# A change to a kernel

A Trainium2 kernel in Tile. Each change is traced through the code before it is run; then its result is given, and at the end why.

## The inputs

From the reference program:

~~~python
D_MODEL = 1024
BATCH = 1
SEQ = 2048
DEPTH = 1
DEC_BATCH = 1
DEC_SEQ = 64
PAST_LEN = 1024
CHUNK = 64
N_META = 16
EPS = 1e-6
F32 = jnp.float32
SSD_HEADS = 8
SSD_HEAD_DIM = 64
SSD_INNER = SSD_HEADS * SSD_HEAD_DIM
SSD_GROUPS = 2
SSD_STATE = 128
SSD_CONV = 4
SSD_CONV_DIM = SSD_INNER + 2 * SSD_GROUPS * SSD_STATE
SSD_IN = SSD_INNER + SSD_CONV_DIM + SSD_HEADS
RW_HEADS = 8
RW_HEAD_DIM = 64
RW_DIM = RW_HEADS * RW_HEAD_DIM
RW_DECAY_LORA = 64
RW_A_LORA = 64
RW_GATE_LORA = 128
RW_IN = 3 * RW_DIM + RW_DECAY_LORA + RW_A_LORA + RW_GATE_LORA
RW_GN_EPS = 64e-5
HG_HEADS = 4
HG_KEY = 128
HG_VAL = 128
HG_KDIM = HG_HEADS * HG_KEY
HG_VDIM = HG_HEADS * HG_VAL
HG_IN = 2 * HG_KDIM + 2 * HG_VDIM
D_MIX = SSD_INNER + RW_DIM + HG_VDIM
N_IN = SSD_IN + RW_IN + HG_IN
D_FF = -(-8 * D_MODEL // (3 * 256)) * 256
EXP_CLAMP = 60.0
kernel_name = 'hymba_ssd_rwkv7_hgrn2_stream_step'
~~~

The reference program's inputs, by name, type and shape:

~~~text
x_prompt: float32 [1, 2048, 1024]
x_sample: float32 [1, 64, 1024]
state_ssm: float32 [1, 1, 8, 64, 128]
state_conv: float32 [1, 1, 3, 1024]
state_rwkv: float32 [1, 1, 8, 64, 64]
state_shift: float32 [1, 1, 1792]
state_hgrn: float32 [1, 1, 4, 128, 128]
meta_tokens: float32 [16, 1024]
norm1_w: float32 [1, 1024]
w_in: float32 [1, 1024, 5384]
conv_w: float32 [1, 4, 1024]
conv_b: float32 [1, 1024]
dt_bias: float32 [1, 8]
a_log: float32 [1, 8]
d_skip: float32 [1, 8]
ssd_norm_w: float32 [1, 512]
rw_mu: float32 [1, 1792]
rw_w0: float32 [1, 512]
rw_w2: float32 [1, 64, 512]
rw_a0: float32 [1, 512]
rw_a2: float32 [1, 64, 512]
rw_g2: float32 [1, 128, 512]
rw_kk: float32 [1, 512]
rw_ka: float32 [1, 512]
rw_rk: float32 [1, 512]
rw_lnx_w: float32 [1, 512]
rw_lnx_b: float32 [1, 512]
hg_lb_logits: float32 [1, 512]
hg_norm_w: float32 [1, 512]
w_out: float32 [1, 1536, 1024]
norm2_w: float32 [1, 1024]
w_gate: float32 [1, 1024, 2816]
w_up: float32 [1, 1024, 2816]
w_down: float32 [1, 2816, 1024]
final_norm_w: float32 [1024]
~~~

## The kernel

This version passes the check below. Parts that the changes do not touch are left out, as marked.

~~~python
import math
from contextlib import ExitStack
import numpy as np
import concourse.bass as bass
import concourse.tile as tile
from concourse import mybir
F32 = mybir.dt.float32
F32R = mybir.dt.float32r
BF16 = mybir.dt.bfloat16
U8 = mybir.dt.uint8
AF = mybir.ActivationFunctionType
ALU = mybir.AluOpType
PSUM = bass.MemoryType.PSUM
DRAM = bass.MemoryType.DRAM
MUL, ADD, SUB, MAX, MIN = ALU.mult, ALU.add, ALU.subtract, ALU.max, ALU.min
P = 128
D = 1024
KD = D // P
DFF = 2816
NFF = DFF // P
NT = 17
LEN = [80] + [128] * 16
CHUNKS = [[0, 1, 2], [3, 4, 5], [6, 7, 8], [9, 10, 11], [12, 13, 14], [15, 16]]
BLOCKS = [[0, 1], [2, 3], [4, 5]]
EARLY = [[0, 1, 2], [3, 4, 5], [6, 7, 8]]
LATE = [[9, 10, 11, 12], [13, 14, 15, 16]]
SUPER = EARLY + LATE
GB, SB_ = 2, 3
RB, WB = 3, 5
HEAD = 4
EPS = 1e-6
CDEC = math.exp(-0.5)
CF = 2
GKS = 1
GLO = 3
URB = 6
RWX, HSX, HSD = 1.08, 1.03, 6.0
COL = 1 / 2360
AHEAD = 4
KOUT = [8, 9, 10, 11, 0, 1, 2, 3, 4, 5, 6, 7]
DB, UB = 1, 5
DSTEP = (-1, 2, 6, 9)
FW = 3
NH = 4
SWITCH = 18
PRE = 3
TAIL = 4
CW = 384
Z0, XBC0, DT0, RW0, HG0 = 0, 512, 1536, 1544, 3336
_CV = {}
_n = 0
for _name, _w in (
    ("convw", 32), ("convb", 8), ("ssdw", 4), ("mu", 14),
    ("kk", 4), ("ka", 4), ("rk", 4), ("lnw", 4), ("lnb", 4), ("lbl", 4), ("hgw", 4),
    ("shift0", 14), ("conv0", 24), ("wa0", 8), ("vmask", 1), ("smask", 1),
):
    _CV[_name] = (_n, _n + _w)
    _n += _w
NCV = _n
NCB = 24
def _bc(ap, dim, n):
    u = ap.unsqueeze(dim)
    shape = list(u.shape)
    shape[dim] = n
    return u.broadcast_to(shape)
def body(tc, A, O, blocks=None, supers=None, dbg=None):
    nc = tc.nc
    V, S, G, T = nc.vector, nc.scalar, nc.gpsimd, nc.tensor
    sbs = BLOCKS if blocks is None else blocks
    supers = SUPER if supers is None else supers
    last_tile = CHUNKS[sbs[-1][-1]][-1]
    es = ExitStack()
    def pool(st, name, bufs=1, **kw):
        return st.enter_context(tc.tile_pool(name=name, bufs=bufs, **kw))
# ... lines 75 to 79 left out
    def mk(p, shape, dt=F32, tag=None, bufs=None):
        uid[0] += 1
        kw = {} if bufs is None else {"bufs": bufs}
        return p.tile(list(shape), dt, tag=tag, name=f"{tag}_{uid[0]}", **kw)
    def const(name, shape, dt=F32, p=None):
        return (p or mc).tile(list(shape), dt, tag=name, name=name)
    def cload(name, shape, src=None, p=None):
        t = const(name, shape, p=p)
        nc.sync.dma_start(t, A[name] if src is None else src)
        return t
    def mm(out, lhsT, rhs, start, stop, more=False):
        return T.matmul(out, lhsT, rhs, start=start, stop=stop, skip_group_check=more)
    def in_turn(ins):
        for a, b in zip(ins, ins[1:]):
            tc.add_manual_dep(b.ins, a.ins.name, mybir.DependencyInfo(
                mybir.DependencyClass.NoSync, mybir.DependencyReason.DATA), reason="in turn")
    flat = lambda ap: ap.rearrange("p a b -> p (a b)")
    by = lambda ap, n: ap.rearrange("p (a b) -> p a b", b=n)
    h64 = lambda ap: by(ap, 64)
    ring = pool(es, "ring")
    gps = pool(es, "gps", space=PSUM)
    mx = pool(stA, "mx", side="right")
    mps = pool(stA, "mps", space=PSUM)
    dtp = pool(stA, "dtp", side="right")
    dst = mk(dtp, [P, CW], tag="dst", bufs=1)
    stG = ExitStack()
    gp = pool(stG, "gp")
    def x_rows(t):
        if t == 0:
            return [(A["x_sample"], 0, 64), (A["meta"], 64, 16)]
        return [(A["x_prompt"][(t - 1) * P:t * P, :], 0, P)]
    def fetch(tiles):
        xs = []
        for t in tiles:
            xt = mk(gp, [P, D], tag="x", bufs=3)
            for src, r0, n in x_rows(t):
                nc.sync.dma_start(xt[r0:r0 + n], src)
            xs.append(xt)
        return xs
    def norm_rows(p, name, tag="nw"):
        w = mk(p, [P, D], tag=tag, bufs=1)
        nc.sync.dma_start(w, A[name].partition_broadcast(P))
        return w
    x0 = fetch(CHUNKS[sbs[0][0]][:1])
    nw1 = norm_rows(gp, "norm1")
    ident = cload("ident", [P, P], p=cst)
    cv = cload("cvec", [P, NCV])
    cb = cload("cbc", [P, NCB], A["cbc"].partition_broadcast(P))
    c = lambda n: cv[:, _CV[n][0]:_CV[n][1]]
    b4 = lambda ap: _bc(ap, 2, P)
    half = const("half", [P, 8], p=cst)
    G.memset(half, -0.5)
    epsk = const("epsk", [P, 1])
    G.memset(epsk, 1e-12)
    rmask = const("rmask", [P, 8, 64], BF16)
    G.memset(rmask, 1.0)
    G.memset(rmask[:, :, 0:1], 0.0)
    Pt = const("Pt", [P, 8, 65])
    G.memset(Pt[:, :, 0:1], 1.0)
    TT = const("TT", [P, 8, 64])
    G.memset(TT, 0.0)
    carry, scarry = const("carry", [P, 14]), const("scarry", [P, 14])
    ccarry, sccarry = const("ccarry", [P, 8, 3]), const("sccarry", [P, 8, 3])
    lb, oml, tmp4, mx4 = (const(n, [P, 4]) for n in ("lb", "oml", "tmp4", "mx4"))
    V.tensor_copy(mx4, c("lbl"))
    V.tensor_tensor(tmp4, c("lbl"), mx4, SUB)
    S.activation(tmp4, tmp4, AF.Exp)
    V.reciprocal(mx4, tmp4)
    V.tensor_tensor(tmp4, tmp4, mx4, MUL)
    V.tensor_tensor(lb, tmp4, tmp4, SUB)
    V.tensor_scalar(oml, lb, -1.0, 1.0, MUL, ADD)
    nea = const("nea", [P, 8])
    S.activation(nea, cb[:, 8:16], AF.Exp)
    V.tensor_scalar(nea, nea, -1.0, None, MUL)
    omu = const("omu", [P, 14])
    V.tensor_scalar(omu, c("mu"), -1.0, 1.0, MUL, ADD)
    cwh = const("cwh", [P, 40])
    V.tensor_scalar(cwh, cv[:, _CV["convw"][0]:_CV["convb"][1]], 0.5, None, MUL)
    kah = const("kah", [P, 4])
    V.tensor_scalar(kah, c("ka"), 0.5, None, MUL)
    wab = const("wab", [P, 8])
    V.tensor_scalar(wab, c("wa0"), 0.5, None, MUL)
    hgwh = const("hgwh", [P, 4])
    V.tensor_scalar(hgwh, c("hgw"), 0.5, None, MUL)
    NG = {"rw": 14, "hg": 20, "ss": 12}
    scr = {(g, ci): dram.tile([P, len(CHUNKS[ci]), n, P], F32, tag=f"{g}{ci}", name=f"{g}{ci}")
           for g, n in NG.items() for ci in range(len(CHUNKS))}
    cscr = [dram.tile([len(ts), 8, P], F32, tag=f"cu{ci}", name=f"cu{ci}") for ci, ts in enumerate(CHUNKS)]
    yscr = [[dram.tile([P, 4, P], F32, tag=f"y{k}_{t}", name=f"y{k}_{t}") for t in range(NT)] for k in range(3)]
    where = {t: (ci, j) for ci, ts in enumerate(CHUNKS) for j, t in enumerate(ts)}
    gbank = lambda: mk(gps, [P, 512], tag="g", bufs=4)
    units = [0]
    split = {}
    def load_unit(src):
        key = str(src)
        wt = mk(ring, [P, 2, 512], F32, tag="w", bufs=WB)
        hi, lo = wt[:, 0].bitcast(F32R), wt[:, 1].bitcast(F32R)
# ... lines 177 to 180 left out
        nc.sync.dma_start(raw, src)
        S.activation(hi, raw, AF.Copy)
        units[0] += 1
        (G if units[0] % 4 < GLO else V).tensor_tensor(lo, raw, wt[:, 0], SUB)
        d = split[key] = dram.tile([P, 2, 512], F32, tag=f"w{units[0]}", name=f"w{units[0]}")
        nc.sync.dma_start(d, wt)
        return hi, lo
    def inv_rms(p, ss, n, w, mult, eps):
        V.tensor_scalar(ss[:n], ss[:n], mult, eps, MUL, ADD)
        rs = mk(p, [P, w], tag=f"rs{w}", bufs=2)
        G.tensor_tensor(rs[:n], ss[:n], half[:n, 0:w], ALU.pow)
        return rs
    def rms_scaled(p, xt, n, wbc, hs, dump=None):
        ss = mk(p, [P, 1], tag="ss", bufs=2)
        if dump is not None:
            S.activation(dump, by(xt[:n], P), AF.Square, accum_out=ss[:n])
        else:
            s2 = mk(p, [P, 2], tag="s2", bufs=2)
            for k4 in range(2):
                S.activation(hs[k4][:n], xt[:n, k4 * 512:k4 * 512 + 512], AF.Square, accum_out=s2[:n, k4:k4 + 1])
            V.tensor_tensor(ss[:n], s2[:n, 0:1], s2[:n, 1:2], ADD)
        rs = inv_rms(p, ss, n, 1, 1.0 / D, EPS)
        for k4 in range(2):
            cs = slice(k4 * 512, k4 * 512 + 512)
            V.scalar_tensor_tensor(hs[k4][:n], xt[:n, cs], rs[:n], wbc[:n, cs], MUL, MUL)
    def transposed(h, k4, n, hi, lo, col, bank):
        pt = by(bank(), P)
        for k in range(4):
            T.transpose(pt[:, k, :n], h[:n, k * P:(k + 1) * P], ident[:n, :n])
        ho, lw = (x[:, 4 * k4:4 * k4 + 4, col:col + n] for x in (hi, lo))
        S.activation(ho, pt[:, :, :n], AF.Copy)
        V.tensor_tensor(lw, pt[:, :, :n], ho.bitcast(F32), SUB)
    def gemm_cm(w, hTs):
        banks = [gbank() for _ in hTs]
        for k0 in range(0, KD, 4):
            hi, lo = load_unit(w[:, k0 * P:(k0 + 4) * P])
            for ps, ((hhi, hlo), n) in zip(banks, hTs):
                for k in range(k0, k0 + 4):
                    wh, wl = (x[:, (k - k0) * P:(k - k0 + 1) * P] for x in (hi, lo))
                    mm(ps[:, :n], wh, hhi[:, k, :n], k == 0, False)
                    mm(ps[:, :n], wh, hlo[:, k, :n], False, False)
                    mm(ps[:, :n], wl, hhi[:, k, :n], False, k == KD - 1)
                yield 12 * n * COL
        return banks
    def gemm_tm(w, hT, tiles):
        banks = [gbank() for _ in tiles]
        for k in range(KD):
            wh, wl = load_unit(w[k * P:(k + 1) * P, :])
            for ps, (o, n) in zip(banks, tiles):
                a, l = (x[:, k, o:o + n] for x in hT)
                mm(ps[:n], a, wh, k == 0, False)
                mm(ps[:n], a, wl, False, False)
                mm(ps[:n], l, wh, False, k == KD - 1)
            yield 3 * len(tiles) * 512 * COL
        return banks
    def gemm_dt(w, hTs):
        banks = [gbank() for _ in hTs]
        raw = mk(ring, [P, 512], tag="raw", bufs=RB)
        nc.sync.dma_start(raw[:, :8 * KD], w)
        wt = by(mk(ring, [P, 2, 512], F32, tag="w", bufs=WB)[:, 0, :16 * KD].bitcast(F32R), 16)
        wr = by(raw[:, :8 * KD], 8)
        S.activation(wt[:, :, 0:8], wr, AF.Copy)
        V.tensor_tensor(wt[:, :, 8:16], wr, wt[:, :, 0:8].bitcast(F32), SUB)
        for ps, ((hhi, hlo), n) in zip(banks, hTs):
            for k in range(KD):
                mm(ps[:16, :n], wt[:, k], hhi[:, k, :n], k == 0, False)
                mm(ps[:16, :n], wt[:, k], hlo[:, k, :n], False, k == KD - 1)
            yield 16 * n * COL
        return banks
    class Chunk:
        def __init__(self, ci):
            self.ci, self.tiles = ci, CHUNKS[ci]
            self.lens = [LEN[t] for t in self.tiles]
            self.N = sum(self.lens)
            self.nt = len(self.tiles)
            self.offs = [sum(self.lens[:i]) for i in range(self.nt)]
            self.first = self.tiles[0] == 0
        def fetch(self):
            self.x = fetch(self.tiles)
        def load(self):
            hi, lo = self.hT = [mk(gp, [P, KD, CW], F32R, tag=tag, bufs=2) for tag in ("hhi", "hlo")]
            hs = [(xt[:, :512], xt[:, 512:]) for xt in self.x]
            for j, n in enumerate(self.lens):
                o = self.offs[j]
                rms_scaled(gp, self.x[j], n, nw1, hs[j], hi[:n, :, o:o + P])
                yield 0.0
                for k4 in range(2):
                    transposed(hs[j][k4], k4, n, hi, lo, o, gbank)
                    yield 0.5
        def store(self, g, ct, st):
            d = scr[g, self.ci]
            if self.first:
                nc.sync.dma_start(d[:, 0, ct, 0:80], st[:, 0:80])
                nc.sync.dma_start(d[:, 1:, ct, :], by(st[:, 80:self.N], P))
            else:
                nc.sync.dma_start(d[:, :, ct, :], by(st[:, :self.N], P))
        def stage(self):
            return mk(gp, [P, CW], tag="stage", bufs=SB_)
        def rw(self, ct, ps):
            N = self.N
            raw = mk(gp, [P, CW + 8], tag="graw", bufs=GB)
            st = self.stage()
            S.activation(st[:, :N], ps[:, :N], AF.Copy, scale=omu[:, ct:ct + 1])
            if self.first:
                G.tensor_copy(raw[:, 0:1], c("shift0")[:, ct:ct + 1])
                G.memset(raw[:, 65:66], 0.0)
                S.activation(raw[:, 1:65], ps[:, 0:64], AF.Copy)
# ... lines 288 to 300 left out
        def hg(self, ct, ps):
            N = self.N
# ... lines 303 to 318 left out
        def rows(self, g, s0, w, fn):
            banks = yield from gemm_tm(w, self.hT, list(zip(self.offs, self.lens)))
            for j, (n, ps) in enumerate(zip(self.lens, banks)):
                for hf in range(2):
                    st = self.stage()[:, :256]
                    if n < P:
                        G.memset(st[64:], 0.0)
                    fn(st[:n], ps[:n, 256 * hf:256 * hf + 256])
                    nc.sync.dma_start(scr[g, self.ci][:, j, s0 + 2 * hf:s0 + 2 * hf + 2, :], by(st, P))
        def v(self):
            return self.rows("hg", 8, A["w_v"], lambda st, ps: S.activation(st, ps, AF.Copy))
        def z(self):
            def gate(st, ps):
                S.activation(st, ps, AF.Tanh, scale=0.5)
                V.scalar_tensor_tensor(st, st, 1.0, ps, ADD, MUL)
            return self.rows("ss", 8, A["w_z"], gate)
        def xb(self, ct, ps):
            N = self.N
            raw = mk(gp, [P, CW + 8], tag="graw", bufs=GB)
            if self.first:
                M = N + 3
                G.tensor_copy(raw[:, 0:3], by(c("conv0"), 3)[:, ct, :])
# ... lines 341 to 344 left out
            else:
                M = N
# ... lines 347 to 364 left out
        def dt(self, ps):
# ... lines 366 to 398 left out
            V.scalar_tensor_tensor(res[:, 0, :nt], pl, 2.0, dx, MUL, ADD)
            if self.first:
                V.tensor_scalar(res[:, 0, 0], res[:, 0, 0], c("vmask"), None, MUL)
            la = res[:, 1]
            V.tensor_tensor(la[:, :nt], res[:, 0, :nt], _bc(nea, 1, nt), MUL)
            j0 = 1 if self.first else 0
            yield
            p1 = gbank()[:, 0:72].rearrange("p (a j h) -> p a j h", a=3, h=8)
            mm(flat(p1[:, 0, j0:nt]), triu, flat(la[:, j0:nt]), True, True)
            mm(flat(p1[:, 1, j0:nt]), ones, flat(la[:, j0:nt]), True, True)
            if self.first:
                mm(p1[:, 0, 0], triu0, la[:, 0], True, True)
                mm(p1[:, 1, 0], blk1, la[:, 0], True, True)
                mm(p1[:, 2, 0], ones[0:64, :], la[0:64, 0], True, True)
            cu = mk(dtp, [P, 3, 8], tag="cu", bufs=4)
            ex = mk(dtp, [P, 3, 3, 8], tag="ex", bufs=4)
            V.tensor_copy(cu[:, :nt], p1[:, 0, :nt])
            V.tensor_copy(ex[:, 0, :nt], p1[:, 0, :nt])
            V.tensor_tensor(ex[:, 1, :nt], p1[:, 1, :nt], cu[:, :nt], SUB)
            V.tensor_copy(ex[:, 2, j0:nt], p1[:, 1, j0:nt])
            if self.first:
                V.tensor_copy(ex[:, 2, 0], p1[:, 2, 0])
            S.activation(ex[:, :, :nt], ex[:, :, :nt], AF.Exp)
            if self.first:
                V.tensor_scalar(ex[:, 0, 0], ex[:, 0, 0], c("smask"), None, MUL)
            yield
            pt = gbank()
            for j in range(nt):
                T.transpose(pt[:8, j * P:(j + 1) * P], cu[:, j], ident)
            S.activation(st[:8, :nt * P], pt[:8, :nt * P], AF.Copy)
            nc.sync.dma_start(cscr[self.ci].rearrange("j h i -> h j i"), by(st[:8, :nt * P], P))
            self.dtres, self.cu, self.ex = res, cu, ex
    chunk = {ci: Chunk(ci) for ci in sum(sbs, [])}
    first = chunk[sbs[0][0]]
    first.x = x0 + fetch(first.tiles[1:])
    def g1(cis, fn, w, cts, after=None):
        for ct in cts:
            banks = yield from gemm_cm(w[ct], [(chunk[ci].hT, chunk[ci].N) for ci in cis])
            for ci, ps in zip(cis, banks):
                getattr(chunk[ci], fn)(ct, ps)
            if after:
                after(ct)
    CB_ = 2
    cbank = lambda: mk(mps, [P, 512], tag="c", bufs=CB_)
    hbank = lambda: mk(mps, [P, 512], tag="h", bufs=1)
    ur = lambda: mk(mx, [P, 512], tag="ur", bufs=URB)
    us = lambda: mk(mx, [P, 512], tag="us", bufs=UB)
    b4k = lambda: mk(mx, [P, 1024], tag="b4k", bufs=3)
    def head_sums(x, y, s):
        V.tensor_tensor(s, x, y, MUL)
        hi, lo = ur().bitcast(F32R), ur().bitcast(F32R)
        S.activation(hi, s, AF.Copy)
        V.tensor_tensor(lo, s, hi.bitcast(F32), SUB)
        yield 2.0
        ps = cbank()
        mm(ps, blk1r, hi, True, False)
        mm(ps, blk1r, lo, False, True)
        return ps
    def rw_mixer(t):
        ci, j = where[t]
        n = LEN[t]
        rin = mk(mx, [P, 14, P], tag="rin", bufs=1)
        if t == 0:
            G.memset(rin[:, :, 80:], 0.0)
# ... lines 463 to 466 left out
        sg = mk(mx, [P, P], tag="sg", bufs=1)
# ... lines 468 to 485 left out
        S.activation(cum, cum, AF.Exp, scale=CDEC)
# ... lines 487 to 492 left out
        S.activation(flat(kp), pss, AF.Ln, bias=epsk)
        S.activation(flat(kp), flat(kp), AF.Exp, scale=-0.5)
# ... lines 495 to 509 left out
        BK = b4k().rearrange("p (a b c) -> p a b c", b=2, c=64)
# ... lines 511 to 513 left out
        L = mk(mx, [P, 2, 8, P], tag="L", bufs=1)
# ... lines 515 to 527 left out
        psc = dram.tile([2, 2, 8, 32, 32], F32, tag="psc", name=f"psc{t}", bufs=2)
# ... lines 529 to 550 left out
        Z = b4k().rearrange("p (c h q) -> p c h q", c=2, q=64)
# ... lines 552 to 565 left out
        psx = dram.tile([32, 32, 32], F32, tag="psx", name=f"psx{t}", bufs=2)
# ... lines 567 to 572 left out
        XA, XT = ur(), ur()
# ... lines 574 to 577 left out
        py = cbank()
# ... lines 579 to 596 left out
        before = []
        for cc in range(2):
# ... lines 599 to 611 left out
            RH = ur()
# ... lines 613 to 643 left out
        streams.append(Stream(rw_tail(t, po, sg, bv), RWX))
    def rw_tail(t, po, sg, bv):
        of = ur()
        os_ = h64(of)
# ... lines 648 to 654 left out
        rs, rs2 = mk(mx, [P, 8], tag="rs8", bufs=1), mk(mx, [P, 8], tag="rs8b", bufs=1)
# ... lines 656 to 674 left out
        ci, j = where[t]
# ... lines 676 to 765 left out
        ss = mk(mx, [P, 4], tag="hss", bufs=1)
# ... lines 767 to 770 left out
        rs = inv_rms(mx, ss, P, 4, 1.0 / P, EPS)
# ... lines 772 to 797 left out
        ci, j = where[t]
# ... lines 799 to 817 left out
        S.activation(dec, dec, AF.Exp, scale=-1.0)
# ... lines 819 to 872 left out
        ss = sm("sss", 2)
        for g in range(2):
            S.activation(yi[:, g * 256:(g + 1) * 256], yb[:, g * 256:(g + 1) * 256], AF.Square, accum_out=ss[:, g:g + 1])
        rs = inv_rms(mx, ss, P, 2, 1.0 / 256, 4 * EPS)
# ... lines 877 to 886 left out
    def hs_mixer(t):
        live = [hg_mixer(t), ss_mixer(t)]
        while live:
            live = [g for g in live if next(g, g) is not g]
            yield HSD
# ... lines 892 to 894 left out
    class Stream:
        def __init__(self, gen, scale):
            self.gen, self.scale, self.t, self.live = gen, scale, now[0], True
        def step(self):
            d = next(self.gen, None)
            if d is None:
                self.live = False
            else:
                self.t = max(self.t, now[0] - 1.0) + d * self.scale
    def mixers(kind, fn):
        for t in range(last_tile + 1):
            while t not in ready[kind]:
                yield 0.5
            yield from fn(t)
    def weave(*gens):
        gens = list(gens)
        while gens:
            for g in list(gens):
                d = next(g, None)
                if d is None:
                    gens.remove(g)
                else:
                    yield d
    def flow(gen):
        for cost in gen:
            now[0] += cost
            for s in list(streams):
                while s.live and s.t <= now[0]:
                    s.step()
            streams[:] = [s for s in streams if s.live]
    def drain(keys):
        while not all(k in done for k in keys):
            for s in list(streams):
                s.step()
            streams[:] = [s for s in streams if s.live]
    ALLY = lambda tiles: [(k, t) for k in range(3) for t in tiles]
    RWA = 64
    flow(first.load())
    triu = cload("triu", [P, P])
    triu0 = cload("triu0", [P, P])
    wa2 = cload("wa2", [P, 512])
    g2 = cload("g2", [P, 512])
    hgm = const("hgm", [P, 6, P], U8)
    raw8 = by(mk(mx, [P, 1024], tag="b4k", bufs=3), P)
    nc.sync.dma_start(raw8[:, 0:6], A["hgmask"])
    nc.sync.dma_start(raw8[:, 6], A["blk1"])
    G.memset(raw8[:, 7], 1.0)
    V.tensor_copy(hgm, raw8[:, 0:6])
    xinit = const("xinit", [P, 8, 32], U8)
    raw_ = mk(mx, [P, 1024], tag="b4k", bufs=3)
    rawx = by(raw_[:, 0:256], 32)
    nc.sync.dma_start(rawx, A["xinit"])
    V.tensor_copy(xinit, rawx)
    rwmask = const("rwmask", [P, P], BF16)
    nc.sync.dma_start(raw_[:, 256:384], A["rwmask"])
    V.tensor_copy(rwmask, raw_[:, 256:384])
    blk1r, onesr = const("blk1r", [P, P], F32R), const("onesr", [P, P], F32R)
    V.tensor_copy(blk1r, raw8[:, 6])
    V.tensor_copy(onesr, raw8[:, 7])
    blk1, ones = blk1r.bitcast(F32), onesr.bitcast(F32)
    Shg, Sss = const("Shg", [P, 4, P]), const("Sss", [P, 512])
    Srw = mk(mx, [P, 4, P], tag="Srw", bufs=3)
    state = [Srw]
    G.memset(Srw, 0.0)
    for e in range(2):
        nc.sync.dma_start(Srw[64 * e:64 * e + 64, :, 64 * e:64 * e + 64], A["rw_s0"][64 * e:64 * e + 64])
    nc.sync.dma_start(Shg, A["hg_s0"])
    nc.sync.dma_start(Sss, A["ss_s0"])
    def projection():
        for si, sb in enumerate(sbs):
            tiles = sum([CHUNKS[ci] for ci in sb], [])
            head = (lambda ci: chunk[ci].v()) if si else (lambda ci: g1([ci], "rw", A["w_rw"], range(HEAD)))
            yield from head(sb[0])
            for ci in sb[1:]:
                if si == 0:
                    chunk[ci].fetch()
                yield from chunk[ci].load()
                yield from head(ci)
            yield from g1(sb, "rw", A["w_rw"], range(0 if si else HEAD, 14))
            ready["rw"] += tiles
            banks = yield from gemm_dt(A["w_dt"], [(chunk[ci].hT, chunk[ci].N) for ci in sb])
            dts = [chunk[ci].dt(ps) for ci, ps in zip(sb, banks)]
            def after(ct):
                if ct in DSTEP:
                    for d in dts:
                        next(d, None)
            after(-1)
            yield from g1(sb, "hg", A["w_hg"], range(12), after)
            yield from g1(sb, "xb", A["w_xb"], range(8))
            nxt = sbs[si + 1] if si + 1 < len(sbs) else []
            if nxt:
                chunk[nxt[0]].fetch()
            if si == 0:
                for ci in sb:
# ... lines 989 to 995 left out
            ready["hs"] += tiles
# ... lines 997 to 1005 left out
    if dbg is not None:
        drain(ALLY(range(last_tile + 1)))
        for k in range(3):
            for ci in sum(sbs, []):
                for t in CHUNKS[ci]:
                    nc.sync.dma_start(dbg["y"][k, t], yscr[k][t])
    def squares(p, xt, n, hf, s2):
        dump = mk(p, [P, 512], tag="w2k", bufs=4)
        S.activation(dump[:n], xt[:, hf * 512:hf * 512 + 512], AF.Square, accum_out=s2[:n, hf:hf + 1])
    def final_norm(p, xt, t, n, fw, queue, s2=None):
        ss = mk(p, [P, 1], tag="ss", bufs=2)
        if s2 is None:
            s2 = mk(p, [P, 2], tag="s2", bufs=2)
            squares(p, xt, n, 0, s2)
        squares(p, xt, n, 1, s2)
        V.tensor_tensor(ss[:n], s2[:n, 0:1], s2[:n, 1:2], ADD)
        rs = inv_rms(p, ss, n, 1, 1.0 / D, EPS)
        for hf in range(2):
            cs = slice(hf * 512, hf * 512 + 512)
            V.scalar_tensor_tensor(xt[:, cs], xt[:, cs], rs[:n], fw[:n, cs], MUL, MUL)
            queue.dma_start(O["y_prompt"][(t - 1) * P:t * P, cs] if t else O["y_sample"][:, cs], xt[:, cs])
    class Ffn:
        def __init__(self, fp, tiles):
            self.fp, self.tiles, self.W = fp, tiles, FW * P
            self.due = None
            self.nt = len(tiles)
            self.lens = [P if t else 64 for t in tiles]
            self.N = sum(self.lens)
            self.offs = [sum(self.lens[:i]) for i in range(self.nt)]
        def w2k(self):
            return mk(self.fp, [P, 512], tag="w2k", bufs=4)
        def hl(self, p, tag, n, bufs=1):
            return [mk(p, [P, n, self.W], F32R, tag=tag + x, bufs=bufs) for x in ("hi", "lo")]
        def rows(self, m, hl, k0, yr=None):
            for i, t in enumerate(self.tiles):
                yr = yr or mk(self.fp, [P, 4, P], tag="yr", bufs=2)
                nc.sync.dma_start(yr, yscr[m][t])
                hi, lo = (x[:, k0:k0 + 4, i * P:i * P + P] for x in hl)
                S.activation(hi, yr, AF.Copy)
                V.tensor_tensor(lo, yr, hi.bitcast(F32), SUB)
                yr = None
        def start(self):
            yr = mk(self.fp, [P, 4, P], tag="yr", bufs=2)
            self.y3 = self.hl(self.fp, "y3", 4)
            self.rows(2, self.y3, 0, yr)
# ... lines 1051 to 1060 left out
            def scaled(i):
                hs[i] = self.w2k(), self.w2k()
                rms_scaled(fp, acc[:, i, :], self.lens[i], nw, hs[i])
            def add(i):
                n = self.lens[i]
                V.tensor_tensor(acc[:n, i, cs], banks[i][:n], acc[:n, i, cs], ADD)
            def mms(i, k, wh, wl):
                yh, yl = (ya[0][:, k], ya[1][:, k]) if k < 8 else (y3[0][:, k - 8], y3[1][:, k - 8])
                ti = slice(i * P, i * P + P)
                mm(banks[i], yh[:, ti], wh, k == KOUT[0], False)
                mm(banks[i], yh[:, ti], wl, False, False)
                mm(banks[i], yl[:, ti], wh, False, k == KOUT[-1])
# ... lines 1073 to 1098 left out
        def ffn(self, fa, fb):
            NS = slice(0, self.N)
# ... lines 1101 to 1115 left out
        def rest(self):
            f0, mhi, mlo = self.due
            fw = norm_rows(self.fp, "fw")
            wds = [self.down_units(f0, hf) for hf in range(2)]
            for i in range(self.nt):
                for hf in range(2):
                    self.down_tile(i, hf, mhi, mlo, wds[hf])
                    yield 3 * CF * 512 * COL
                self.final(i, fw)
        def down(self, f0, mhi, mlo):
            for hf in range(2):
                wds = self.down_units(f0, hf)
                for i in range(self.nt):
                    self.down_tile(i, hf, mhi, mlo, wds)
                    yield 3 * CF * 512 * COL
        def down_units(self, f0, hf):
            return [load_unit(A["w_down"][f * P:(f + 1) * P, hf * 512:hf * 512 + 512]) for f in range(f0, f0 + CF)]
        def down_tile(self, i, hf, mhi, mlo, wds):
            o, n, cs = self.offs[i], self.lens[i], slice(hf * 512, hf * 512 + 512)
            ps = gbank()
            for f, (hi, lo) in enumerate(wds):
                a, l = mhi[:, f, o:o + P], mlo[:, f, o:o + P]
                mm(ps, a, hi, f == 0, False)
                mm(ps, a, lo, False, False)
                mm(ps, l, hi, False, f == CF - 1)
            V.tensor_tensor(self.acc[:n, i, cs], ps[:n], self.acc[:n, i, cs], ADD)
        def final(self, i, fw):
            t, n = self.tiles[i], self.lens[i]
            final_norm(self.fp, self.acc[:n, i, :], t, n, fw, G)
    if supers:
# ... lines 1146 to 1165 left out
        def t_sums(key, q, queue):
            def ld(n):
                r = mk(ring, [P, 512], tag="raw", bufs=RB)
                queue.dma_start(r, q[n])
                return r
            def st(n, r):
                d = tdram[key, n] = dram.tile([P, 512], F32, tag=f"{key}{n}", name=f"{key}{n}")
                G.dma_start(d, r)
# ... lines 1174 to 1184 left out
        def quarters(key, kk):
            if key in ("w_gate", "w_up"):
                return [A[key][2 * kk + f][:, h * 512:h * 512 + 512] for h in range(2) for f in range(2)]
            if key == "wo":
                k = kk // 2 * 4 + kk % 2
                return [A["w_out"][d, k + 2 * h] for h in range(2) for d in range(2)]
            return [A["w_down"][(2 * kk + h) * P:(2 * kk + h + 1) * P, d * 512:d * 512 + 512] for h in range(2) for d in range(2)]
        def prep_sums():
            for key, kks in (("wo", (4, 5, 0, 1, 2, 3)), ("w_gate", range(PRE)), ("w_up", range(PRE))):
                for kk in kks:
                    t_sums(f"{key}{kk}", quarters(key, kk), nc.sync)
                    yield 35.0
        def parts(raw):
            wt = mk(ring, [P, 2, 512], F32, tag="w", bufs=WB)
            hi, lo = wt[:, 0].bitcast(F32R), wt[:, 1].bitcast(F32R)
            S.activation(hi, raw, AF.Copy)
            V.tensor_tensor(lo, raw, wt[:, 0], SUB)
            return hi, lo
        def b_part(key, kk, n):
            if n[0] == "b":
                return load_unit(quarters(key, kk)[("b11", "b12", "b21", "b22").index(n)])
            raw = mk(ring, [P, 512], tag="raw", bufs=RB)
            nc.sync.dma_start(raw, tdram[f"{key}{kk}", n])
            return parts(raw)
        PRODS = [("a11", "b11", 0, True, (0, 0)), ("s3", "t3", 1, True, (1, 1)), ("s2", "t2", 0, False, (1, 0)),
# ... lines 1210 to 1219 left out
                def mms(j, kk, op, wu):
                    (ah, al), (wh, wl) = op, wu
                    js = slice(j * P, j * P + P)
                    mm(ps[j], ah[:, js], wh, fresh and kk == order[0], False, not fresh)
                    mm(ps[j], ah[:, js], wl, False, False, not fresh)
                    mm(ps[j], al[:, js], wh, False, kk == order[-1], not fresh)
# ... lines 1226 to 1247 left out
        def op_tile(tag="op"):
            if tag == "op":
                opn[0] += 1
                p, tag, bufs = (lq, "op", 3) if opn[0] % 4 else (lqx, "opx", 1)
            else:
                p, bufs = lqa, 3
            o = mk(p, [P, 2, 4, 512], F32, tag=tag, bufs=bufs)
            return o[:, 0].bitcast(F32R), o[:, 1].bitcast(F32R)
        def to_parts(hi, lo, src):
            S.activation(hi, src, AF.Copy)
            V.tensor_tensor(lo, src, hi.bitcast(F32), SUB)
        tile_of = lambda h, j: LATE[h][j]
        xs2 = [[dram.tile([P, D], F32, tag=f"xs{h}{j}", name=f"xs{h}{j}") for j in range(NH)] for h in range(2)]
# ... lines 1261 to 1279 left out
        lo_ = pool(stO, "lo", reuse_waits="tile")
# ... lines 1281 to 1288 left out
        hs = {}
# ... lines 1290 to 1308 left out
        def scaled(h, j):
            hs[h, j] = [mk(lo_, [P, 512], tag="w2k", bufs=4) for _ in range(2)]
            rms_scaled(lo_, acc[h][j], P, nw, hs[h, j])
            G.dma_start(xs2[h][j], acc[h][j])
        def turned(h, j, k4):
            pt = by(ybank(), P)
            for k in range(4):
                T.transpose(pt[:, k, :], hs[h, j][k4][:, k * P:(k + 1) * P], ident)
            return pt
        hop = {}
        def second_rows(a):
            if a == "s1":
                for j in range(2):
                    scaled(1, j)
# ... lines 1323 to 1358 left out
        msc = {(n, g): dram.tile([P, 4, 512], F32, tag=f"m{n}{g}", name=f"m{n}{g}") for n, *_ in PRODS for g in range(3)}
        def columns(key, i):
            q = dict(zip(("b11", "b12", "b21", "b22"), quarters(key, i)))
            raw = {}
            if i >= PRE:
# ... lines 1364 to 1371 left out
                raw = {"t3": b22, "t1": b12, "t2": b11, "t4": b21}
            def prod(ps, a, b, first=True):
                hi, lo = parts(raw[b]) if b in raw else b_part(key, i, b)
                ah, al = hop[a]
                for k in range(4):
                    wh, wl = (x[:, k * P:(k + 1) * P] for x in (hi, lo))
                    mm(ps, wh, ah[:, k], first and k == 0, False, not first)
                    mm(ps, wh, al[:, k], False, False, not first)
                    mm(ps, wl, ah[:, k], False, k == 3, not first)
            def copy(tag, ps, bufs):
                r = mk(lc if tag[1] == "2" else lp, [P, 512], tag=tag, bufs=bufs)
                with tc.high_priority() if i < PRE else ExitStack():
                    S.activation(r, ps, AF.Copy)
                return r
            add = lambda r, ps: V.tensor_tensor(r, ps, r, ADD)
            pre = i < PRE
            def second(first):
                nonlocal x, c21, c22
                if first:
                    y = xbank() if pre else ybank()
                    prod(y, "a22", "t4")
                    c21 = copy("c21", y, 6)
                else:
                    x = xbank()
                    prod(x, "s1", "t1")
                    c22 = copy("c22", x, 4)
# ... lines 1398 to 1423 left out
            def __init__(self, i):
                self.i, self.gens, self.out = i, [columns("w_gate", i), columns("w_up", i)], [None, None]
            def step(self):
                for n, g in enumerate(self.gens):
                    try:
                        next(g)
                    except StopIteration as e:
                        self.out[n] = e.value
# ... lines 1432 to 1464 left out
        def m_group(name, kks):
            n = len(kks)
            hi, lo = op_tile()
            for a in range(0, n, 2):
                w = min(2, n - a)
                raw = mk(lm, [P, 2, 512], tag="mraw", bufs=3)
                nc.sync.dma_start(raw[:, :w], msc[name, kks[0] // 4][:, a:a + w])
                to_parts(hi[:, a:a + w], lo[:, a:a + w], raw[:, :w])
            return [(hi[:, i], lo[:, i]) for i in range(n)]
        ahead_ = m_group("a11", range(4))
        sq = [mk(l2, [P, 2], tag="sq", bufs=NH) for _ in range(NH)]
        def rows_done(a):
            for j in range(NH):
                if a == "s1":
                    final_norm(l2, acc[1][j], tile_of(1, j), P, fw, G)
                elif a == "a12":
                    squares(l2, acc[0][j], P, 0, sq[j])
# ... lines 1482 to 1492 left out
        stA.close()
    es.close()
def _chan(a):
    a = a.reshape(-1, a.shape[-1] // P, P)
    return a.transpose(2, 0, 1).reshape(P, -1)
def _cm_units(w, cols):
    w = w[:, cols[0]:cols[1]]
    n = w.shape[1] // P
    return np.ascontiguousarray(w.reshape(KD, P, n, P).transpose(2, 1, 0, 3).reshape(n, P, KD * P))
def _tm_units(w, ku, kt=KD):
    n = w.shape[1]
    return np.ascontiguousarray(w.reshape(kt // ku, ku, P, n).transpose(0, 2, 1, 3).reshape(kt // ku, P, ku * n))
def prep(inp):
    g = {k: np.asarray(v) for k, v in inp.items()}
    f4 = np.float32
    A = {}
    w = g["w_in"][0]
    A["x_prompt"] = g["x_prompt"][0]
    A["x_sample"] = g["x_sample"][0]
    A["meta"] = g["meta_tokens"]
    A["w_rw"] = _cm_units(w, (RW0, RW0 + 1792))
    A["w_hg"] = np.concatenate([_cm_units(w, (HG0, HG0 + 1024)), _cm_units(w, (HG0 + 1536, HG0 + 2048))])
    A["w_v"] = w[:, HG0 + 1024:HG0 + 1536]
    A["w_xb"] = _cm_units(w, (XBC0, XBC0 + 1024))
    A["w_z"] = w[:, Z0:Z0 + 512]
    A["w_dt"] = w[:, DT0:DT0 + 8].reshape(KD, P, 8).transpose(1, 0, 2).reshape(P, KD * 8)
    wo = g["w_out"][0]
    A["w_out"] = np.stack([wo[:, 512 * i:512 * i + 512].reshape(12, P, 512) for i in range(2)])
    A["w_gate"] = _cm_units(g["w_gate"][0], (0, DFF))
    A["w_up"] = _cm_units(g["w_up"][0], (0, DFF))
    A["w_down"] = g["w_down"][0]
    A["fw"] = g["final_norm_w"].reshape(1, D)
    A["norm1"], A["norm2"] = g["norm1_w"].reshape(1, D), g["norm2_w"].reshape(1, D)
    rowi = np.arange(P)
    vec = {
        "convw": g["conv_w"][0], "convb": g["conv_b"],
        "ssdw": g["ssd_norm_w"], "mu": g["rw_mu"], "kk": g["rw_kk"], "ka": g["rw_ka"], "rk": g["rw_rk"],
        "lnw": g["rw_lnx_w"], "lnb": g["rw_lnx_b"], "lbl": g["hg_lb_logits"], "hgw": g["hg_norm_w"],
        "shift0": g["state_shift"][0],
    }
    cols = [_chan(vec[n]) if n in vec else None for n in _CV]
    names = list(_CV)
    cols[names.index("conv0")] = g["state_conv"][0, 0].reshape(3, 8, P).transpose(2, 1, 0).reshape(P, 24)
    cols[names.index("wa0")] = np.concatenate([_chan(g["rw_w0"]), _chan(g["rw_a0"])], axis=1)
    cols[names.index("vmask")] = (rowi < 80).astype(f4).reshape(P, 1)
    cols[names.index("smask")] = (rowi < 64).astype(f4).reshape(P, 1)
    A["cvec"] = np.concatenate(cols, axis=1)
    A["cbc"] = np.concatenate([g["dt_bias"][0], g["a_log"][0], g["d_skip"][0]]).reshape(1, NCB)
    A["wa2"] = np.concatenate([g["rw_w2"][0], g["rw_a2"][0]], axis=0)
    A["g2"] = g["rw_g2"][0]
    A["rw_s0"] = g["state_rwkv"][0, 0].reshape(4, 2, 64, 64).transpose(1, 3, 0, 2).reshape(P, 4, 64)
    A["hg_s0"] = g["state_hgrn"][0, 0].transpose(1, 0, 2)
    A["ss_s0"] = g["state_ssm"][0, 0].transpose(2, 0, 1).reshape(P, 512)
    A["ident"] = np.eye(P, dtype=f4)
    s, t = rowi[:, None], rowi[None, :]
    A["rwmask"] = np.where(t >= 64, (t % 64) > (s % 64), (t % 64) >= (s % 64)).astype(f4)
    A["triu"] = (t >= s).astype(f4)
    A["triu0"] = ((t >= s) & (t // 64 == s // 64)).astype(f4)
    A["blk1"] = (t // 64 == s // 64).astype(f4)
    A["xinit"] = (4 * np.arange(8)[None, :, None] + (rowi // 32)[:, None, None] == np.arange(32)[None, None, :]).astype(f4)
    hm = [((s // (2 * b) == t // (2 * b)) & (s // b % 2 == 0) & (t // b % 2 == 1)) for b in (1, 2, 4, 8, 16, 32, 64)]
    hm = [hm[0], hm[1] & (s % 2 == 0), hm[1] & (s % 2 == 1), hm[2], hm[3] | hm[4] | hm[5] | hm[6], hm[3] | hm[4] | hm[5]]
    A["hgmask"] = np.stack(hm, axis=1).astype(f4)
    return {k: np.ascontiguousarray(v) for k, v in A.items()}
OUTS = {
    "y_prompt": (2048, D), "y_sample": (64, D),
# ... lines 1559 to 1561 left out
def post(r):
    def states(p):
        ssm = r[p + "_ssm"].reshape(P, 8, 64).transpose(1, 2, 0)
        conv = r[p + "_conv"].transpose(2, 1, 0).reshape(3, 1024)
        rw = r[p + "_rwkv"].reshape(2, 64, 4, 64).transpose(2, 0, 3, 1).reshape(8, 64, 64)
        sh = r[p + "_shift"].transpose(1, 0).reshape(1792)
        return tuple(np.ascontiguousarray(a)[None, None] for a in (ssm, conv, rw, sh, r[p + "_hgrn"]))
    return (r["y_prompt"][None], r["y_sample"][None]) + states("p") + states("s")
def kernel(**inputs):
    import concourse.bacc as _bacc
    from concourse.bass_utils import run_bass_kernel_spmd as _run
    arrays = prep(inputs)
    nc = _bacc.Bacc("TRN2", target_bir_lowering=False, num_devices=1)
    A = {n: nc.dram_tensor("in_" + n, a.shape, mybir.dt.from_np(a.dtype), kind="ExternalInput").ap()
         for n, a in arrays.items()}
    O = {n: nc.dram_tensor("out_" + n, s, F32, kind="ExternalOutput").ap() for n, s in OUTS.items()}
    with tile.TileContext(nc, schedule_with_timeline_sim=True) as tc:
        body(tc, A, O)
    r = _run(nc, [{"in_" + n: a for n, a in arrays.items()}], core_ids=[0])
    return post({n: r.results[0]["out_" + n] for n in OUTS})
~~~

## The check

Each version is built for the chip and then run in the instruction-level simulator with its race detector on. The run must end, and the outputs must be finite and agree with the reference within bounds. A version can fail by a data race, a semaphore race, a deadlock, NaN or inf, wrong values, a read of memory that it has not written, or a refusal by the build. The simulator fills memory that was never written with NaN and refuses most reads of bytes that still belong to an earlier tile. Tile gives a tile its slot at its first write; tiles of one tag take their slots in the order in which the code first writes them, while other ready work may be reordered; a deadlock over slots is found when the kernel is built.

## Change 1, to the kernel above

~~~diff
--- before.py
+++ after.py
@@ -52,7 +52,7 @@
 for _name, _w in (
     ("convw", 32), ("convb", 8), ("ssdw", 4), ("mu", 14),
     ("kk", 4), ("ka", 4), ("rk", 4), ("lnw", 4), ("lnb", 4), ("lbl", 4), ("hgw", 4),
-    ("shift0", 14), ("conv0", 24), ("wa0", 8), ("vmask", 1), ("smask", 1),
+    ("shift0", 14), ("conv0", 24), ("wa0", 8), ("vmask", 1), ("smask", 1), ("norm1", 8),
 ):
     _CV[_name] = (_n, _n + _w)
     _n += _w
@@ -108,20 +108,30 @@
         if t == 0:
             return [(A["x_sample"], 0, 64), (A["meta"], 64, 16)]
         return [(A["x_prompt"][(t - 1) * P:t * P, :], 0, P)]
-    def fetch(tiles):
-        xs = []
-        for t in tiles:
-            xt = mk(gp, [P, D], tag="x", bufs=3)
+    def squares_of(tiles, buf):
+        ss = mk(gp, [P, 4], tag="xss", bufs=2)
+        if tiles[0] == 0:
+            G.memset(ss, 1.0)
+        for j, t in enumerate(tiles):
+            xt = buf()
             for src, r0, n in x_rows(t):
                 nc.sync.dma_start(xt[r0:r0 + n], src)
-            xs.append(xt)
-        return xs
+            xt = xt[:LEN[t]]
+            S.activation(xt, xt, AF.Square, accum_out=ss[:LEN[t], j:j + 1])
+        return ss
+    def turned_rows(ci):
+        xT = mk(gp, [P, KD, CW], tag="xT", bufs=1)
+        n = sum(LEN[t] for t in CHUNKS[ci])
+        for k in range(0, KD, 4):
+            nc.sync.dma_start(xT[:, k:k + 4, :n], A[f"xt{ci}"][:, k:k + 4])
+        return xT
     def norm_rows(p, name, tag="nw"):
         w = mk(p, [P, D], tag=tag, bufs=1)
         nc.sync.dma_start(w, A[name].partition_broadcast(P))
         return w
-    x0 = fetch(CHUNKS[sbs[0][0]][:1])
-    nw1 = norm_rows(gp, "norm1")
+    c0 = sbs[0][0]
+    ss0 = squares_of(CHUNKS[c0], lambda: mk(mx, [P, 1024], tag="b4k", bufs=3))
+    xT0 = turned_rows(c0)
     ident = cload("ident", [P, P], p=cst)
     cv = cload("cvec", [P, NCV])
     cb = cload("cbc", [P, NCB], A["cbc"].partition_broadcast(P))
@@ -256,17 +266,29 @@
             self.offs = [sum(self.lens[:i]) for i in range(self.nt)]
             self.first = self.tiles[0] == 0
         def fetch(self):
-            self.x = fetch(self.tiles)
+            self.ss = squares_of(self.tiles, lambda: mk(gp, [P, D], tag="xq", bufs=1))
+            self.xT = turned_rows(self.ci)
         def load(self):
             hi, lo = self.hT = [mk(gp, [P, KD, CW], F32R, tag=tag, bufs=2) for tag in ("hhi", "hlo")]
-            hs = [(xt[:, :512], xt[:, 512:]) for xt in self.x]
+            N, xT, ss = self.N, self.xT, self.ss
+            V.tensor_scalar(ss, ss, 1.0 / D, EPS, MUL, ADD)
+            rs = mk(gp, [P, 4], tag="xrs", bufs=2)
+            G.tensor_tensor(rs, ss, half[:, 0:4], ALU.pow)
+            dg, rb = by(self.stage(), P), self.stage()
             for j, n in enumerate(self.lens):
-                o = self.offs[j]
-                rms_scaled(gp, self.x[j], n, nw1, hs[j], hi[:n, :, o:o + P])
-                yield 0.0
-                for k4 in range(2):
-                    transposed(hs[j][k4], k4, n, hi, lo, o, gbank)
-                    yield 0.5
+                V.tensor_scalar(dg[:n, j, :n], ident[:n, :n], rs[:n, j:j + 1], None, MUL)
+            yield 1.0
+            ps = gbank()
+            for j, n in enumerate(self.lens):
+                mm(ps[:, self.offs[j]:self.offs[j] + n], ones[:n], dg[:n, j, :n], True, True)
+            S.activation(rb[:, :N], ps[:, :N], AF.Copy)
+            yield 1.0
+            for k in range(0, KD, 2):
+                for i in (k, k + 1):
+                    V.scalar_tensor_tensor(xT[:, i, :N], xT[:, i, :N], c("norm1")[:, i:i + 1], rb[:, :N], MUL, MUL)
+                S.activation(hi[:, k:k + 2, :N], xT[:, k:k + 2, :N], AF.Copy)
+                V.tensor_tensor(lo[:, k:k + 2, :N], xT[:, k:k + 2, :N], hi[:, k:k + 2, :N].bitcast(F32), SUB)
+                yield 1.0
         def store(self, g, ct, st):
             d = scr[g, self.ci]
             if self.first:
@@ -430,7 +452,7 @@
             self.dtres, self.cu, self.ex = res, cu, ex
     chunk = {ci: Chunk(ci) for ci in sum(sbs, [])}
     first = chunk[sbs[0][0]]
-    first.x = x0 + fetch(first.tiles[1:])
+    first.ss, first.xT = ss0, xT0
     def g1(cis, fn, w, cts, after=None):
         for ct in cts:
             banks = yield from gemm_cm(w[ct], [(chunk[ci].hT, chunk[ci].N) for ci in cis])
@@ -929,6 +951,11 @@
             streams[:] = [s for s in streams if s.live]
     ALLY = lambda tiles: [(k, t) for k in range(3) for t in tiles]
     RWA = 64
+    onesr = const("onesr", [P, P], F32R)
+    one_ = mk(mx, [P, P], tag="sg", bufs=1)
+    G.memset(one_, 1.0)
+    V.tensor_copy(onesr, one_)
+    ones = onesr.bitcast(F32)
     flow(first.load())
     triu = cload("triu", [P, P])
     triu0 = cload("triu0", [P, P])
@@ -938,7 +965,6 @@
     raw8 = by(mk(mx, [P, 1024], tag="b4k", bufs=3), P)
     nc.sync.dma_start(raw8[:, 0:6], A["hgmask"])
     nc.sync.dma_start(raw8[:, 6], A["blk1"])
-    G.memset(raw8[:, 7], 1.0)
     V.tensor_copy(hgm, raw8[:, 0:6])
     xinit = const("xinit", [P, 8, 32], U8)
     raw_ = mk(mx, [P, 1024], tag="b4k", bufs=3)
@@ -948,10 +974,9 @@
     rwmask = const("rwmask", [P, P], BF16)
     nc.sync.dma_start(raw_[:, 256:384], A["rwmask"])
     V.tensor_copy(rwmask, raw_[:, 256:384])
-    blk1r, onesr = const("blk1r", [P, P], F32R), const("onesr", [P, P], F32R)
+    blk1r = const("blk1r", [P, P], F32R)
     V.tensor_copy(blk1r, raw8[:, 6])
-    V.tensor_copy(onesr, raw8[:, 7])
-    blk1, ones = blk1r.bitcast(F32), onesr.bitcast(F32)
+    blk1 = blk1r.bitcast(F32)
     Shg, Sss = const("Shg", [P, 4, P]), const("Sss", [P, 512])
     Srw = mk(mx, [P, 4, P], tag="Srw", bufs=3)
     state = [Srw]
@@ -1502,11 +1527,18 @@
 def _tm_units(w, ku, kt=KD):
     n = w.shape[1]
     return np.ascontiguousarray(w.reshape(kt // ku, ku, P, n).transpose(0, 2, 1, 3).reshape(kt // ku, P, ku * n))
+def _turned(g, ci):
+    x = np.concatenate([g["x_sample"][0], g["meta_tokens"], g["x_prompt"][0]], axis=0)
+    at = np.cumsum([0] + LEN)
+    x = x[at[CHUNKS[ci][0]]:at[CHUNKS[ci][-1] + 1]]
+    return x.T.reshape(KD, P, -1).transpose(1, 0, 2)
 def prep(inp):
     g = {k: np.asarray(v) for k, v in inp.items()}
     f4 = np.float32
     A = {}
     w = g["w_in"][0]
+    for ci in range(len(CHUNKS)):
+        A[f"xt{ci}"] = _turned(g, ci)
     A["x_prompt"] = g["x_prompt"][0]
     A["x_sample"] = g["x_sample"][0]
     A["meta"] = g["meta_tokens"]
@@ -1522,13 +1554,13 @@
     A["w_up"] = _cm_units(g["w_up"][0], (0, DFF))
     A["w_down"] = g["w_down"][0]
     A["fw"] = g["final_norm_w"].reshape(1, D)
-    A["norm1"], A["norm2"] = g["norm1_w"].reshape(1, D), g["norm2_w"].reshape(1, D)
+    A["norm2"] = g["norm2_w"].reshape(1, D)
     rowi = np.arange(P)
     vec = {
         "convw": g["conv_w"][0], "convb": g["conv_b"],
         "ssdw": g["ssd_norm_w"], "mu": g["rw_mu"], "kk": g["rw_kk"], "ka": g["rw_ka"], "rk": g["rw_rk"],
         "lnw": g["rw_lnx_w"], "lnb": g["rw_lnx_b"], "lbl": g["hg_lb_logits"], "hgw": g["hg_norm_w"],
-        "shift0": g["state_shift"][0],
+        "shift0": g["state_shift"][0], "norm1": g["norm1_w"],
     }
     cols = [_chan(vec[n]) if n in vec else None for n in _CV]
     names = list(_CV)
~~~

### Trace

1. Hunks in order.
- `_CV` gains `("norm1", 8)`: `NCV` goes from 134 to 142, and tile `cvec` grows with it.
- `fetch`, tag "x" and tag "nw" in `gp` give way to `squares_of` (tag "xss", `[P, 4]`, bufs 2) and `turned_rows` (tag "xT", `[P, 8, 384]`, bufs 1). The row buffers come from "b4k" for the first chunk and from "xq", bufs 1, later.
- `Chunk.load` is rewritten: tags "xrs" and "stage" (two), one `gbank`, and writes to `hhi`/`hlo`.
- `first.ss, first.xT` replace `first.x`.
- `onesr`/`ones` move ahead of `flow(first.load())`, by way of tag "sg" in `mx`. `raw8[:, 7]` is no longer set.
- Host: `_turned`, `xt0` to `xt5`, `norm1` moved into `cvec`, and `A["norm1"]` dropped.

2. Does the longer `_CV` shift an earlier column? "norm1" is last, so every earlier offset stays, `cwh`'s slice `convw`..`convb` included. `cols = [_chan(vec[n]) if n in vec else None ...]` gives 1024/128 = 8 columns, `[P, 8]`, with channel `k*128+p` at `[p, k]`. The index `c("norm1")[:, i:i + 1]` matches xT's layout. This closes.

3. Is the host transposition right? `LEN` cumulates to 0, 80, 208, 336, ... Chunk 0 takes rows 0 to 336, chunk 1 rows 336 to 720, chunk 5 the last 256. The concatenation is 64 sample rows, 16 meta rows, 2048 prompt rows, the order of `x_rows`. `x.T.reshape(8, 128, -1).transpose(1, 0, 2)` is `[P, 8, n]`, as the DMA `A[f"xt{ci}"][:, k:k + 4]` expects. Correct.

4. Space in `gp`, per partition: the old x was 3 × 4096 = 12288 and nw 4096, 16384 together. The new xT is 8 × 384 × 4 = 12288 and xq 4096, again 16384. The small tags xss and xrs, two buffers each, take the place of the old ss and rs1, two buffers each. `cvec` goes from 536 to 568 bytes. Growth is a few tens of bytes.

5. Slots. The three first-chunk row tiles use the three "b4k" slots. Each is read and overwritten by its own Square and then free, so `raw8` and `raw_` follow. "sg" is held by `one_` until the copy into `onesr`; the mixer takes it later. `dg` and `rb` are two of three "stage" slots, first written in the order dg, rb, and freed by the matmul and the last `V.scalar_tensor_tensor`. xT with one buffer: for block 0, chunk 1's `fetch` follows chunk 0's `load` in code order. For later blocks some calls in `projection` are left out; the old tag "x" with three slots also held exactly one full chunk, so the pressure is of the same kind. No wait cycle appears in the printed lines.

6. The new `ones`. `G.memset(one_, 1.0)`, `V.tensor_copy(onesr, one_)` and `ones = onesr.bitcast(F32)` all stand before `flow(first.load())`, so the closure finds the name and bytes. `raw8[:, 7]` was read only by the removed copy. Closed.

7. The broadcast matmuls: `mm(ps[:, o:o+n], ones[:n], dg[:n, j, :n], True, True)`. Chunk 0 has K = 80 at columns 0:80, K = 128 at 80:208 and at 208:336, one bank, 336 of 512 columns. Each has start set; the Trainium skill's PSUM page says that a later start clears bits and not data, and none of these adds afterwards. `ones` against a diagonal gives rs of column t on all 128 partitions. `S.activation(rb[:, :N], ps[:, :N], AF.Copy)` reads exactly the written columns. ScalarE may read PSUM, and dg is in SBUF. This holds.

8. The scaling: each channel row gets `xT * norm1 * rb`, then hi by Copy and lo by the difference, over `:N` only. xT is filled over `:n` with n = N. GpSimd's pow works on SBUF operands. Legal and covered.

9. Who writes all of `ss` before it is read? The read is `V.tensor_scalar(ss, ss, 1.0 / D, EPS, MUL, ADD)` on the full `[P, 4]`. The writers are `if tiles[0] == 0: G.memset(ss, 1.0)` and, per tile, `accum_out=ss[:LEN[t], j:j + 1]`.
- Chunk 0: tiles 0, 1, 2. The memset covers columns 0 to 3 and rows 80 to 127 of column 0; columns 0, 1, 2 are then replaced. All four columns hold values.
- Chunk 1: tiles 3, 4, 5, `tiles[0] == 3`, no memset. j takes 0, 1, 2. Column 3 gets no write on any partition.
- Chunk 5: tiles 15, 16; columns 2 and 3 get no write.

10. Does anything narrow the read for chunk 1? `self.ss = squares_of(...)` returns the whole tile, and `load` takes `ss = self.ss` unsliced. `rs` is then computed over `[P, 4]`, column 3 too. Only `rs[:n, j:j + 1]` with j < 3 feeds dg, so the bad column never reaches an output value; it is nonetheless an operand of the VectorE instruction, and then of the GpSimd pow.

11. What do those bytes hold? "xss" has two slots. Chunk 0 takes one by its memset and chunk 1 the other by its first accumulator write. Column 3 of that second slot has no write by this tile: it is fresh memory, filled with NaN, or bytes left by an earlier tile. Chunk 2 gets a slot used before, whose column 3 was written under an earlier tile, and reads it too. No schedule changes that, since no such write exists in the code. Chunk 1 is loaded in block 0, by the printed `chunk[ci].fetch()` and `yield from chunk[ci].load()`.

12. Remaining names: `norm_rows` is kept for "fw", and the dropped `A["norm1"]` has no printed reader left. `rms_scaled` and `half` stay in use; `half[:, 0:4]` is within `[P, 8]` and set before `load`.

13. Weighing: arithmetic, layout, banks, slots and space all check out in the printed lines. The one certain fault is the full-width read of `ss` in `load` for every chunk but the first, met at chunk 1, where column 3 has no writer. The unused column keeps final outputs from being wrong, so a stop at the read of unwritten bytes is the expected form, with NaN on the way the nearest alternative. The forecast is a failure by a read of memory that was never written.

Verdict before the run: it reads memory that it has not written, or goes out of bounds (chance of passing: 7 in 100).

### Result

The version read memory that it had not written, or went out of bounds.

~~~text
RuntimeError: Attempt to read data for sbuf tensor xss_45_490 (id: 78) accessed memory that's partially uninitialized
~~~

## Trying a fix

Steps 9 to 11 found this fault. The message's `xss_45_490` is a tile of tag "xss", and "partially uninitialized" fits its column 3 in chunk 1. Narrowing `ss`, `rs` and `half` to `self.nt` columns covers chunk 5 too and adds no instruction.

~~~diff
--- before.py
+++ after.py
@@ -271,8 +271,8 @@
         def load(self):
             hi, lo = self.hT = [mk(gp, [P, KD, CW], F32R, tag=tag, bufs=2) for tag in ("hhi", "hlo")]
-            N, xT, ss = self.N, self.xT, self.ss
+            N, xT, ss = self.N, self.xT, self.ss[:, :self.nt]
             V.tensor_scalar(ss, ss, 1.0 / D, EPS, MUL, ADD)
-            rs = mk(gp, [P, 4], tag="xrs", bufs=2)
-            G.tensor_tensor(rs, ss, half[:, 0:4], ALU.pow)
+            rs = mk(gp, [P, 4], tag="xrs", bufs=2)[:, :self.nt]
+            G.tensor_tensor(rs, ss, half[:, 0:self.nt], ALU.pow)
             dg, rb = by(self.stage(), P), self.stage()
             for j, n in enumerate(self.lens):
~~~

Chunk 0 reads three columns, all set by the memset and the accumulator writes. Later chunks have only tiles of 128 rows, so each of their three or two columns is whole. Shapes of `ss`, `rs` and `half` agree, and `rs[:n, j:j + 1]` stays inside them. No space is added. What remains is a fault hidden behind this one, such as the one "xT" slot against left-out lines of `projection`; that seems unlikely. Chance of passing: 84 in 100.

The patched version passed the check.

The pass confirms that the read of unwritten columns was the fault and that no deadlock or wrong value was hidden behind it; the patched version was not run on a chip. The patch cures the fault: the read itself is gone, with no added instruction or wait, and nothing of the change is given up. The message names no chunk, so chunk 1 rests on the code. The forecast's doubt about the "xT" slot rested on left-out lines of `projection`. No other printed place shows the same slip.

## Why change 1 failed

An operand that an elementwise VectorE or GpSimd instruction reads, as here, may not cover bytes that its tile never had written, even where no later instruction uses the result. The rule comes from the check. Before the change each tile of rows had its own `[P, 1]` sum, and `inv_rms` read it as `ss[:n]`, the same rows that had been written, so no column could be left over.

On a chip (not run) the stray columns would pass through elementwise operations only, and `rs[:n, j:j + 1]` with j below nt never takes them. By the code the outputs would be unharmed; only the checker objects.

The trace in hindsight. The forecast before the first run was right. Steps 9 and 10 decided it and hold. Step 1's "`NCV` goes from 134 to 142" holds on a recount: the widths 32, 8, 4, 14, seven fours from kk to hgw, 14, 24, 8, 1, 1 sum to 134, and "norm1" adds 8. Step 4's "from 536 to 568 bytes" follows at four bytes a column. Step 5's slot argument for later blocks rested on left-out lines of `projection`; the patched version's pass supports it in the simulator.

To carry over. When per-tile statistics are gathered into one small tile and then processed at full width, count the rows and columns written for each chunk, first of all for one that skips the initial memset, and compare them with the rows and columns of the read.
